# A change to a kernel

A Trainium2 kernel in raw Bass. Each change is traced through the code before it is run; then its result is given, and at the end why.

## The inputs

From the reference program:

~~~python
D_MODEL = 1024
BATCH = 1
SEQ = 256
DEPTH = 2
N_HEADS = 16
HEAD_DIM = D_MODEL // N_HEADS
ROPE_DIM = HEAD_DIM // 4
ROPE_THETA = 500000.0
NSA_KV_HEADS = 4
NSA_GROUP = N_HEADS // NSA_KV_HEADS
CMP_BLOCK = 32
CMP_STRIDE = 16
CMP_HIDDEN = 256
SEL_BLOCK = 64
SEL_TOPK = 16
WINDOW = 512
NSA_Q_CHUNK = 128
NSA_Q_DIM = N_HEADS * HEAD_DIM
NSA_KV_DIM = NSA_KV_HEADS * HEAD_DIM
NSA_IN = NSA_Q_DIM + 6 * NSA_KV_DIM + 3 * N_HEADS
MOBA_BLOCK = 256
MOBA_TOPK = 3
MOBA_Q_CHUNK = 64
D_FF = -(-8 * D_MODEL // (3 * 256)) * 256
ALPHA = (2 * DEPTH) ** 0.25
BETA = (8 * DEPTH) ** -0.25
N_NSA = (DEPTH + 1) // 2
N_MOBA = DEPTH // 2
LN_EPS = 1e-5
LARGE = 1e30
kernel_name = 'hybrid_nsa_moba_deepnorm'
~~~

The reference program's inputs, by name, type and shape:

~~~text
x: float32 [1, 256, 1024]
positions: int32 [1, 256]
nsa_w_in: float32 [1, 1024, 2608]
nsa_w_o: float32 [1, 1024, 1024]
nsa_ck_pos: float32 [1, 32, 64]
nsa_ck_w1: float32 [1, 2048, 256]
nsa_ck_w2: float32 [1, 256, 64]
nsa_cv_pos: float32 [1, 32, 64]
nsa_cv_w1: float32 [1, 2048, 256]
nsa_cv_w2: float32 [1, 256, 64]
moba_w_in: float32 [1, 1024, 3072]
moba_w_o: float32 [1, 1024, 1024]
ffn_wg: float32 [2, 1024, 2816]
ffn_wu: float32 [2, 1024, 2816]
ffn_wd: float32 [2, 2816, 1024]
ln1_g: float32 [2, 1024]
ln1_b: float32 [2, 1024]
ln2_g: float32 [2, 1024]
ln2_b: float32 [2, 1024]
~~~

## The kernel

This version passes the check below. Parts that the changes do not touch are left out, as marked.

~~~python
import math
from contextlib import ExitStack
import numpy as np
import concourse.bass as bass
from concourse import mybir
S = 256
D = 1024
HD = 64
NH = 16
KV = 4
HALF = 2
P = 128
KT = D // P
FF = 2816
FC = 256
NFC = FF // FC
CB = 32
CS = 16
NCMP = (S - CB) // CS + 1
HID = 256
ROPE = HD // 4
THETA = 500000.0
ALPHA = (2 * 2) ** 0.25
EPS = 1e-5
SCALE = HD ** -0.5
NEG = -1e30
UNIT = 2048
SLOTS = 3
NSA_CHUNKS = 5
MOBA_CHUNKS = 6
U_NSA = 0
U_WO0 = U_NSA + 2 * NSA_CHUNKS
U_FF0 = U_WO0 + 4
U_MOBA = U_FF0 + 3 * NFC
U_WO1 = U_MOBA + 2 * MOBA_CHUNKS
U_FF1 = U_WO1 + 4
UNITS = U_FF1 + 3 * NFC
NSA_JOBS = 16
MOBA_JOBS = 8
JOBS = NSA_JOBS + MOBA_JOBS
def build(nc, x_rows, x_cols, stream, w_gates, w1, w2, cpos, positions, norms, out):
# ... lines 42 to 45 left out
    ALU = mybir.AluOpType
    ACT = mybir.ActivationFunctionType
    AX = mybir.AxisListType
    with ExitStack() as ctx:
        def sb(name, shape, dt=f32):
            return ctx.enter_context(nc.sbuf_tensor(name, shape, dt))
        def sem(name):
            return ctx.enter_context(nc.semaphore(name))
        raw = sb("raw", [P, SLOTS, UNIT])
        w_hi = sb("w_hi", [P, SLOTS, UNIT], f32r)
        w_lo = sb("w_lo", [P, SLOTS, UNIT], f32r)
# ... lines 57 to 70 left out
        e_cmp = arena[:, 7168:7680].rearrange("p (h n c) -> p h n c", h=HALF, c=16)
# ... lines 72 to 74 left out
        h_hi = sb("h_hi", [P, HALF, 2, P], f32r)
        h_lo = sb("h_lo", [P, HALF, 2, P], f32r)
        last_hi = sb("last_hi", [P, HALF, 2, P], f32r)
        last_lo = sb("last_lo", [P, HALF, 2, P], f32r)
# ... lines 79 to 81 left out
        w2k_sb = sb("w2k_sb", [P, 2, 2, HD])
        w2v_sb = sb("w2v_sb", [P, 2, HD])
        wg_raw = sb("wg_raw", [P, KT, 48])
        wg_hi = sb("wg_hi", [P, KT, 48], f32r)
        wg_lo = sb("wg_lo", [P, KT, 48], f32r)
        cpos_sb = sb("cpos_sb", [P, 2, CS])
        kcz = sb("kcz", [P, KV, 2, 16])
        vcz = blocks_mem[:, 0:1024].rearrange("p (b n d) -> p b n d", b=2, d=HD)
        cmp_stat = sb("cmp_stat", [P, 4, HALF * NH])
# ... lines 91 to 94 left out
        pos_i = sb("pos_i", [P, HALF], i32)
# ... lines 96 to 113 left out
        ps = ctx.enter_context(nc.psum_tensor("ps", [P, 8, 512], f32))
        raw_in = [sem(f"raw_in{s}") for s in range(SLOTS)]
        hi_ready = sem("hi_ready")
        lo_ready = sem("lo_ready")
        w_used = sem("w_used")
        xT_in = [sem(f"xT_in{q}") for q in range(4)]
        first_in = sem("first_in")
        first_hi = sem("first_hi")
        first_lo = sem("first_lo")
        warm = sem("warm")
        x_in = sem("x_in")
        small_in = sem("small_in")
        w1_in = sem("w1_in")
# ... lines 127 to 129 left out
        a_lo_ready = sem("a_lo_ready")
# ... lines 131 to 148 left out
        s_cmp_ready = sem("s_cmp_ready")
# ... lines 150 to 168 left out
        h_hi_ready = sem("h_hi_ready")
        h_lo_ready = sem("h_lo_ready")
# ... lines 171 to 179 left out
        SMALL = 6
        A_X, A_O0, A_N0, A_N1, A_O1 = 4, 12, 16, 20, 28
        KC, VC, Q0, Q1, KS, KW, MQ0, MQ1, MK0, MK1 = range(10)
        X_QUARTERS = ((0, 0), (1, 0), (0, 1), (1, 1))
        def nsa_job(i):
            t, branch = i // 2, i % 2
            s = branch * KV + t // 2
            return t, s, (128 * s + 64, 128 * s), branch == 0, branch == 1
        def moba_job(i):
            return i, i, (192 * i, 192 * i + 64), True, True
        NSA = dict(jobs=NSA_JOBS, job=nsa_job, j0=0, a0=A_X, u=U_WO0)
        MOBA = dict(jobs=MOBA_JOBS, job=moba_job, j0=NSA_JOBS, a0=A_N1, u=U_WO1)
        MOBA_BANKS = [0, 2, 0, 2, 6, 6]
        SUM_BANK = [0, 4, 0, 4]
        acc_flat = ps[:, :, :].rearrange("p b n -> p (b n)")
        x_cols_raw = twice[:, :, :, :, :].rearrange("p h g t d -> p h (g t d)")
        def x_quarter(of, q):
            half, part = X_QUARTERS[q]
            return of[:, half, 512 * part:512 * (part + 1)]
# ... lines 199 to 201 left out
        hT_ps = ps[:, 2, :].rearrange("p (h t r) -> p h t r", h=HALF, t=2)
        def out_ps(t):
            return ps[:, 6 + t % 2, 0:S].rearrange("p (h r) -> p h r", h=HALF)
        win_ps = ps[:, 2:4, :].rearrange("p b (t r) -> p (b t) r", r=S)
        def set_target(k, lo, hi):
            if k in (Q0, Q1, MQ0, MQ1):
                i = k % 2 if k >= MQ0 else k - Q0
                return qT[lo:hi, 4 * i:4 * i + 4, :]
            i = (k - KS) if k < MQ0 else k - MK0
            return kz[lo:hi, 4 * i:4 * i + 4, lo // HD, :]
        @block.sync
        def _(sp):
            def load_x(q):
                sp.dma_start(x_quarter(x_cols_raw, q), x_quarter(x_cols, q)).then_inc(xT_in[q], 16)
            load_x(0)
            sp.dma_start(raw[:, 0, 0:UNIT // 2], stream[0, :, 0:UNIT // 2]).then_inc(first_in, 16)
            load_x(1)
            sp.dma_start(raw[:, 0, UNIT // 2:UNIT], stream[0, :, UNIT // 2:UNIT]).then_inc(raw_in[0], 16)
            load_x(2)
            load_x(3)
            for s in range(1, SLOTS):
                sp.dma_start(raw[:, s, :], stream[s]).then_inc(raw_in[s], 16)
                if s == 1:
                    sp.dma_start(pos_i[:, :], positions).then_inc(small_in, 16)
                    sp.dma_start(wg_raw[:, :, :], w_gates).then_inc(small_in, 16)
                    sp.dma_start(cpos_sb[:, :, :], cpos).then_inc(small_in, 16)
                    sp.dma_start(w2k_sb[:, :, 0, :], w2[:, 0, :, :]).then_inc(small_in, 16)
                    sp.dma_start(w2k_sb[:, :, 1, :], w2[:, 0, :, :]).then_inc(small_in, 16)
                    sp.dma_start(w2v_sb[:, :, :], w2[:, 1, :, :]).then_inc(small_in, 16)
            with sp.Fori(1, UNITS // SLOTS) as t:
                for s in range(SLOTS):
                    sp.wait_ge(lo_ready, (t - 1) * SLOTS + s + 1)
                    unit = stream[bass.ds(t * SLOTS + s, 1), :, :].rearrange("a p n -> (a p) n")
                    sp.dma_start(raw[:, s, :], unit).then_inc(raw_in[s], 16)
            for part in range(4):
                sp.wait_ge(x_ready, 12 + part + 1)
                half, at = part // 2, slice(512 * (part % 2), 512 * (part % 2 + 1))
                sp.dma_start(out[half, :, at], x[:, half, at]).then_inc(stored, 16)
            sp.wait_ge(stored, 16 * 4)
        @block.gpsimd
        def _(gp):
            steps = [0]
            def link(ins):
                steps[0] += 1
                ins.then_inc(g_step, 1)
                gp.wait_ge(g_step, steps[0])
            nc.gpsimd.memset(minus_half[:, :], -0.5).then_inc(warm, 1)
            freqs = np.power(np.float32(THETA), -np.arange(0, ROPE, 2, dtype=np.float32) / np.float32(ROPE))
            for j in range(ROPE // 2):
                nc.gpsimd.memset(inv[:, j:j + 1], float(freqs[j]))
                nc.gpsimd.memset(inv[:, 8 + j:9 + j], float(freqs[j]))
            nc.gpsimd.memset(phase[:, :, 0:8], 0.0)
            nc.gpsimd.memset(phase[:, 0, 8:16], 0.25)
            nc.gpsimd.memset(phase[:, 1, 8:16], math.pi / 2)
            nc.gpsimd.memset(row_ok[:, :], 1.0)
            nc.gpsimd.memset(own_head[:, :], 1.0)
            nc.gpsimd.memset(causal[:, :, :], 0.0)
            nc.gpsimd.memset(cmp_mask[:, :, :], 0.0)
            nc.gpsimd.memset(hidT[:, :, :, :, :], 0.0)
            nc.gpsimd.memset(kcz[:, :, :, :], 0.0)
            nc.gpsimd.memset(ident_b[:, :], 0.0)
            link(nc.gpsimd.memset(ident[:, :], 0.0))
            for m in (ident, ident_b):
                nc.gpsimd.affine_select(out=m[:, :], in_=m[:, :], compare_op=ALU.not_equal, fill=1.0, base=0,
                                        pattern=[[-1, P]], channel_multiplier=1)
            nc.gpsimd.affine_select(out=causal[:, :, :], in_=causal[:, :, :], compare_op=ALU.is_ge, fill=NEG,
                                    base=0, pattern=[[0, 2], [-1, P]], channel_multiplier=1)
            nc.gpsimd.affine_select(out=cmp_mask[:, :, :], in_=cmp_mask[:, :, :], compare_op=ALU.is_ge, fill=NEG,
                                    base=1 - CB, pattern=[[P, HALF], [-CS, 16]], channel_multiplier=1)
            nc.gpsimd.affine_select(out=row_ok[:, :], in_=row_ok[:, :], compare_op=ALU.is_ge, fill=0.0,
                                    base=1 - CB, pattern=[[P, HALF]], channel_multiplier=1)
            link(nc.gpsimd.affine_select(out=own_head[:, :], in_=own_head[:, :], compare_op=ALU.is_ge, fill=0.0,
                                         base=0, pattern=[[-16, 8]], channel_multiplier=1))
            nc.gpsimd.affine_select(out=own_head[:, :], in_=own_head[:, :], compare_op=ALU.is_ge, fill=0.0,
                                    base=15, pattern=[[16, 8]], channel_multiplier=-1).then_inc(consts, 1)
            nc.gpsimd.memset(kz[:, :, :, :], 0.0).then_inc(consts, 1)
            def load_gain(l):
                gp.dma_start(gain[:, 0, :], norms[l, 0:1, :].to_broadcast([P, D])).then_inc(gain_in, 16)
                gp.dma_start(gain[:, 1, :], norms[l, 1:2, :].to_broadcast([P, D])).then_inc(gain_in, 16)
            def roots(l):
                for half in range(HALF):
                    gp.wait_ge(var_ready, 2 * l + half + 1)
                    link(nc.gpsimd.tensor_scalar(var_eps[:, l, half:half + 1], mean_var[:, l, half, 1:2],
                                                 1.0, EPS, ALU.mult, ALU.add))
                    nc.gpsimd.tensor_tensor(rstd[:, l, half:half + 1], var_eps[:, l, half:half + 1],
                                            minus_half[:, :], ALU.pow).then_inc(rstd_ready, 1)
                if l < 3:
                    gp.wait_ge(x_ready, 4 * (l + 1))
                    load_gain(l + 1)
            load_gain(0)
            gp.wait_ge(hid_done, 1)
            nc.gpsimd.memset(values, 0.0).then_inc(v_zero, 1)
            roots(0)
            gp.wait_ge(pv_done, NSA_JOBS)
            nc.gpsimd.memset(values, 0.0).then_inc(v_zero, 1)
            roots(1)
            roots(2)
            roots(3)
        @block.scalar
        def _(act):
            units = [0]
            def copy(dst, src, scale=1.0):
                return nc.scalar.activation(dst, src, ACT.Copy, scale=scale)
            def round_unit(s, arrived, used):
                act.wait_ge(raw_in[s], arrived)
                if used is not None:
                    act.wait_ge(w_used, used)
                copy(w_hi[:, s, :], raw[:, s, :]).then_inc(hi_ready, 1)
            def round_to(end):
                for u in range(units[0], end):
                    round_unit(u % SLOTS, 16 * (u // SLOTS + 1), u - SLOTS + 1 if u >= SLOTS else None)
                units[0] = max(units[0], end)
            def write_twice(b, lo, hi):
                for t in range(2):
                    last = copy(twice[:, :, lo:hi, t, :],
                                rows[:, b, :, HD * lo:HD * hi].rearrange("p h (g d) -> p h g d", d=HD))
                return last
            def copy_set(k):
                act.wait_ge(turned, k + 1)
                if k == Q0:
                    act.wait_ge(consts, 2)
                copy(set_target(k, 0, HD), (win_ps if k == KW else set_ps)[0:HD]).then_inc(set_a, 1)
            act.wait_ge(warm, 1)
            copy(cmp_stat[:, 3, 0:1], minus_half[:, :])
            def x_hi(q):
                act.wait_ge(xT_in[q], 16)
                copy(x_quarter(a_hi_flat, q), x_quarter(x_cols_raw, q)).then_inc(a_hi_ready, 1)
            x_hi(0)
            act.wait_ge(first_in, 16)
            copy(w_hi[:, 0, 0:UNIT // 2], raw[:, 0, 0:UNIT // 2]).then_inc(first_hi, 1)
            x_hi(1)
            act.wait_ge(raw_in[0], 16)
            copy(w_hi[:, 0, UNIT // 2:UNIT], raw[:, 0, UNIT // 2:UNIT]).then_inc(hi_ready, 1)
            units[0] = 1
            x_hi(2)
            x_hi(3)
            round_to(2)
            act.wait_ge(angles_ready, 1)
            nc.scalar.activation(ang[:, 2], ang[:, 1], ACT.Sin).then_inc(sincos_ready, 1)
            round_to(3)
            def load_w1(piece):
                at = slice(CS // 2 * (piece % 2), CS // 2 * (piece % 2 + 1))
                act.dma_start(w1_sb[:, piece // 2, at], w1[:, piece // 2, at]).then_inc(w1_in, 16)
            load_w1(0)
            act.wait_ge(small_in, 16 * SMALL)
            copy(wg_hi[:, :, :], wg_raw[:, :, :]).then_inc(wg_hi_ready, 1)
            round_to(4)
            load_w1(1)
            act.wait_ge(w_used, 2)
            copy(rows[:, 0, :, :], ps[:, 0:2, :]).then_inc(evac, 1)
            round_to(5)
            load_w1(2)
            act.wait_ge(evac, 1)
            act.wait_ge(a_lo_ready, A_X)
            write_twice(0, 4, 8)
            act.wait_ge(roped, 1)
            write_twice(0, 0, 4).then_inc(twice_ready, 1)
            round_to(6)
            load_w1(3)
            act.wait_ge(w_used, 4)
            copy(rows[:, 1, :, :], ps[:, 2:4, :], SCALE).then_inc(evac, 1)
            round_to(8)
            act.wait_ge(w_used, 6)
            copy(rows[:, 0, :, :], ps[:, 0:2, :], SCALE).then_inc(evac, 1)
            copy_set(Q0)
            round_to(9)
# ... lines 368 to 375 left out
            round_to(10)
            act.wait_ge(w_used, 8)
            copy(rows[:, 1, :, :], ps[:, 2:4, :]).then_inc(evac, 1)
            copy_set(Q1)
            act.wait_ge(roped, 4)
# ... lines 381 to 385 left out
            round_to(11)
            act.wait_ge(s_cmp_ready, 1)
            nc.scalar.activation(e_cmp[:, :, :, :], e_cmp[:, :, :, :], ACT.Exp).then_inc(e_cmp_ready, 1)
            round_to(12)
            act.wait_ge(e_cmpT_done, 1)
            copy(e_cmpT, ps[:, 0, :].rearrange("p (b h r) -> p b h r", b=2, h=HALF)).then_inc(e_cmpT_ready, 1)
            copy_set(KS)
            copy_set(KW)
            act.dma_start(x[:, :, :], x_rows).then_inc(x_in, 16)
            round_to(U_WO0 + 2)
            def attend(jobs, job, j0, a0, u, evacuate_values):
                def exp(i):
                    b = i % 2
                    act.wait_ge(max_ready, j0 + i + 1)
                    if i >= 2:
                        act.wait_ge(pT_done, j0 + i - 1)
                    for half in range(HALF):
                        keys = P * (half + 1)
                        for h in range(2):
                            at = 2 * P * half + h * keys
                            last = nc.scalar.activation(probs[:, b, at:at + keys],
                                                        ps[:, 2 - 2 * half + b, h * keys:(h + 1) * keys], ACT.Exp,
                                                        bias=neg_max[:, j0 + i, half, h:h + 1],
                                                        accum_out=sums[:, j0 + i, half, h:h + 1])
                    last.then_inc(p_ready, 1)
                def outputs_hi(i):
                    act.wait_ge(pv_done, j0 + i + 1)
                    t = job(i)[0]
                    copy(a_hi[:, :, t, :], out_ps(t)).then_inc(a_hi_ready, 1)
                exp(0)
                exp(1)
                round_to(u + 2)
                evacuate_values()
                for i in range(jobs):
                    if i >= 2 and job(i - 2)[4]:
                        outputs_hi(i - 2)
                    if i == jobs - 2:
                        round_to(u + 3)
                    act.wait_ge(pT_done, j0 + i + 1)
                    if i >= 2:
                        act.wait_ge(pv_done, j0 + i - 1)
                    copy(probsT[:, i % 2, 0:512], ps[:, 4, :]).then_inc(pT_ready_a, 1)
                    if i + 2 < jobs:
                        exp(i + 2)
                round_to(u + 4)
                for i in range(jobs - 2, jobs):
                    if job(i)[4]:
                        outputs_hi(i)
            def norm_hi(l, u):
                round_to(u + 2)
                for half in range(HALF):
                    for part in range(2):
                        act.wait_ge(xT_done, 4 * l + 2 * half + part + 1)
                        copy(a_hi[:, half, 4 * part:4 * part + 4, :],
                             ps[:, 4 - SUM_BANK[l] + 2 * half + part, :].rearrange("p (k r) -> p k r", k=4)
                             ).then_inc(a_hi_ready, 1)
                    if half == 0:
                        round_to(u + 3)
            def ffn(u0, c0):
                last_chunk = NFC - 1
                def silu_of(c, whole):
                    act.wait_ge(w_used, whole)
                    nc.scalar.activation(silu[:, :, :], ps[:, 0:2, 0:FC], ACT.Silu).then_inc(silu_ready, 1)
                def hidden_hi(c):
                    act.wait_ge(hT_done, c0 + c + 1)
                    copy(last_hi[:, :, :, :] if c is last_chunk else h_hi[:, :, :, :], hT_ps).then_inc(h_hi_ready, 1)
                def round_in(c, j):
                    round_unit((u0 + j) % SLOTS, ((u0 + j) // SLOTS + 1) * 16 + c * 16, 3 * c + (u0 + j - 2))
                act.wait_ge(first_sums, u0 // U_FF1 + 1)
                nc.scalar.activation(silu[:, 0, :], ps[:, 0, 0:FC], ACT.Silu).then_inc(first_silu, 1)
                act.wait_ge(w_used, u0 + 2)
                nc.scalar.activation(silu[:, 1, :], ps[:, 1, 0:FC], ACT.Silu).then_inc(silu_ready, 1)
                round_to(u0 + 4)
                hidden_hi(0)
                round_to(u0 + 5)
                with act.Fori(1, NFC - 1) as c:
                    round_in(c, 2)
                    silu_of(c, 3 * c + (u0 + 1))
                    round_in(c, 3)
                    hidden_hi(c)
                    round_in(c, 4)
                units[0] = u0 + 3 * (NFC - 1) + 2
                c = last_chunk
                round_to(u0 + 3 * c + 3)
                silu_of(c, u0 + 3 * c + 1)
                hidden_hi(c)
                round_to(min(UNITS, u0 + 3 * c + 5))
            def nsa_values():
                act.wait_ge(w_used, U_WO0)
                act.wait_ge(v_zero, 1)
                copy(values[:, :, 0:1024].rearrange("p h (n t d) -> p h n t d", t=2, d=HD)[:, :, :, 1, :],
                     ps[:, 6:8, :].rearrange("p h (n d) -> p h n d", d=HD)).then_inc(evac, 1)
            def moba_values(n):
                act.wait_ge(w_used, U_MOBA + 2 * (4 + n) + 2)
                tiles = values[:, :, 768 * n:768 * (n + 1)].rearrange("p h (t c) -> p h t c", c=192)
                sums_of = ps[:, 6:8, :].rearrange("p h (t j d) -> p h t j d", j=2, d=HD)
                for j in range(2):
                    last = copy(tiles[:, :, :, 128 * j:128 * j + HD], sums_of[:, :, :, j, :])
                last.then_inc(evac, 1)
# ... lines 485 to 488 left out
            for n in range(MOBA_CHUNKS - 1):
                if 2 <= n:
                    copy_set(MQ0 + n - 2)
                round_to(min(U_MOBA + 2 * n + 4, U_WO1))
                act.wait_ge(w_used, U_MOBA + 2 * n + 2)
                b = n % 2
                if n in (2, 3):
                    act.wait_ge(turned, MQ0 + n - 1)
                if n < 4:
                    copy(rows[:, b, :, :], ps[:, 2 * b:2 * b + 2, :], SCALE if n < 2 else 1.0).then_inc(evac, 1)
                else:
                    act.wait_ge(v_zero, 2)
# ... lines 501 to 508 left out
        def _(dve):
            steps = [0]
            units = [0]
            def link(ins):
                steps[0] += 1
                ins.then_inc(v_step, 1)
                dve.wait_ge(v_step, steps[0])
            def step(ins):
                steps[0] += 1
                ins.then_inc(v_step, 1)
                return steps[0]
            def minus(dst, a, b):
                return nc.vector.tensor_tensor(dst, a, b, ALU.subtract)
            def rest_of_unit(s, rounded):
                dve.wait_ge(hi_ready, rounded)
                minus(w_lo[:, s, :], raw[:, s, :], w_hi[:, s, :].bitcast(f32)).then_inc(lo_ready, 1)
            def rest_to(end):
                for u in range(units[0], end):
                    rest_of_unit(u % SLOTS, u + 1)
                units[0] = max(units[0], end)
            def rotate(b, chunks, count, heads):
                dve.wait_ge(evac, chunks)
                r = rows[:, b, :, 0:heads * HD].rearrange("p h (n d) -> p h n d", d=HD)
                t, u = turn[:, 0, :, 0:heads, :], turn[:, 1, :, 0:heads, :]
                def wide(table, lo, hi):
                    return table[:, :, lo:hi].unsqueeze(2).to_broadcast([P, HALF, heads, hi - lo])
                nc.vector.tensor_tensor(t, r[:, :, :, 0:16], wide(cos2, 0, 16), ALU.mult)
                nc.vector.tensor_tensor(u[:, :, :, 0:8], r[:, :, :, 8:16], wide(sin2, 0, 8), ALU.mult)
                link(nc.vector.tensor_tensor(u[:, :, :, 8:16], r[:, :, :, 0:8], wide(sin2, 8, 16), ALU.mult))
                nc.vector.tensor_tensor(r[:, :, :, 0:16], t, u, ALU.add).then_inc(roped, 1)
                dve.wait_ge(roped, count)
            def copy_set(k):
                dve.wait_ge(turned, k + 1)
                nc.vector.tensor_copy(set_target(k, HD, P), (win_ps if k == KW else set_ps)[HD:P]).then_inc(set_v, 1)
            def x_lo(q):
                dve.wait_ge(a_hi_ready, q + 1)
                minus(x_quarter(a_lo_flat, q), x_quarter(x_cols_raw, q),
                      x_quarter(a_hi_flat, q).bitcast(f32)).then_inc(a_lo_ready, 1)
            def first_rest(part, rounded):
                at = slice(UNIT // 2 * part, UNIT // 2 * (part + 1))
                dve.wait_ge(rounded, 1)
                return minus(w_lo[:, 0, at], raw[:, 0, at], w_hi[:, 0, at].bitcast(f32))
            x_lo(0)
            first_rest(0, first_hi).then_inc(first_lo, 1)
            x_lo(1)
            first_rest(1, hi_ready).then_inc(lo_ready, 1)
            units[0] = 1
            x_lo(2)
            x_lo(3)
            rest_to(2)
            dve.wait_ge(small_in, 16 * SMALL)
            dve.wait_ge(consts, 1)
            link(nc.vector.tensor_copy(pos_f[:, :], pos_i[:, :]))
            link(nc.vector.tensor_tensor(ang[:, 0], pos_f[:, :].unsqueeze(2).to_broadcast([P, HALF, 16]),
                                         inv[:, :].unsqueeze(1).to_broadcast([P, HALF, 16]), ALU.mult))
            link(nc.vector.scalar_tensor_tensor(ang[:, 1], ang[:, 0], 1.0 / (2 * math.pi),
                                                phase[:, 0:1, :].to_broadcast([P, HALF, 16]), ALU.mult, ALU.add))
            ROUND = 1.5 * 2.0 ** 23
# ... lines 567 to 574 left out
            LIMIT = 3.1415925
            nc.vector.tensor_scalar(ang[:, 1], ang[:, 0], LIMIT, -LIMIT, ALU.min, ALU.max).then_inc(angles_ready, 1)
            rest_to(3)
            dve.wait_ge(wg_hi_ready, 1)
            minus(wg_lo[:, :, :], wg_raw[:, :, :], wg_hi[:, :, :].bitcast(f32)).then_inc(wg_lo_ready, 1)
            dve.wait_ge(sincos_ready, 1)
            nc.vector.tensor_copy(cos2[:, :, 0:8], ang[:, 2, :, 8:16])
# ... lines 582 to 619 left out
            last.then_inc(kv_cmp_ready, 1)
            dve.wait_ge(s_cmp_done, 1)
            link(nc.vector.tensor_tensor(
                e_cmp[:, :, :, :], ps[:, 1, :].rearrange("p (h n c) -> p h n c", h=HALF, c=16),
                cmp_mask[:, :, :].unsqueeze(2).to_broadcast([P, HALF, NH, 16]), ALU.add))
            link(nc.vector.tensor_reduce(cmp_stat[:, 0, :].rearrange("p (h n) -> p h n", h=HALF), e_cmp, AX.X, ALU.max))
            minus(e_cmp, e_cmp, cmp_stat[:, 0, :].rearrange("p (h n) -> p h n", h=HALF).unsqueeze(3).to_broadcast([P, HALF, NH, 16])).then_inc(s_cmp_ready, 1)
            rest_to(11)
            dve.wait_ge(e_cmp_ready, 1)
            link(nc.vector.tensor_reduce(cmp_stat[:, 1, :].rearrange("p (h n) -> p h n", h=HALF), e_cmp, AX.X, ALU.add))
            link(nc.vector.reciprocal(cmp_stat[:, 2, :], cmp_stat[:, 1, :]))
            dve.wait_ge(gates_ready, 1)
            by_head = cmp_stat[:, 2:4, :].rearrange("p s (h n) -> p s h n", h=HALF)
# ... lines 633 to 640 left out
            def attend(jobs, job, j0, a0, u):
                def row_maxima(i):
                    b = i % 2
                    dve.wait_ge(s_ready, j0 + i + 1)
                    for half in range(HALF):
                        keys = P * (half + 1)
                        last = nc.vector.tensor_reduce(
                            neg_max[:, j0 + i, half, :],
                            ps[:, 2 - 2 * half + b, 0:2 * keys].rearrange("p (h k) -> p h k", h=2), AX.X, ALU.max, negate=True)
                    last.then_inc(max_ready, 1)
                def scale_probs(i):
                    dve.wait_ge(p_ready, j0 + i + 1)
                    link(nc.vector.reciprocal(coef[:, j0 + i, :, :], sums[:, j0 + i, :, :]))
                    if j0 == 0:
                        t, branch = i // 2, i % 2
                        link(nc.vector.tensor_tensor(coef[:, i, :, :], coef[:, i, :, :],
                                                     gates[:, :, 2 * t:2 * t + 2, 1 + branch], ALU.mult))
                    for half in range(HALF):
                        keys = P * (half + 1)
                        for h in range(2):
                            at = slice(2 * P * half + h * keys, 2 * P * half + (h + 1) * keys)
                            last = nc.vector.tensor_scalar(probs[:, i % 2, at], probs[:, i % 2, at],
                                                           coef[:, j0 + i, half, h:h + 1], None, ALU.mult)
                    last.then_inc(p_scaled, 1)
                def outputs_lo(i):
                    t = job(i)[0]
                    dve.wait_ge(a_hi_ready, a0 + t + 1)
                    minus(a_lo[:, :, t, :], out_ps(t), a_hi[:, :, t, :].bitcast(f32)).then_inc(a_lo_ready, 1)
                row_maxima(0)
                row_maxima(1)
                scale_probs(0)
                rest_to(u + 2)
                for i in range(jobs):
                    if i >= 2 and job(i - 2)[4]:
                        outputs_lo(i - 2)
                    if i + 2 < jobs:
                        row_maxima(i + 2)
                    dve.wait_ge(pT_done, j0 + i + 1)
                    if i >= 2:
                        dve.wait_ge(pv_done, j0 + i - 1)
                    nc.vector.tensor_copy(probsT[:, i % 2, 512:768], ps[:, 5, 0:256]).then_inc(pT_ready_v, 1)
                    if i + 1 < jobs:
                        scale_probs(i + 1)
                    if i == jobs - 2:
                        rest_to(u + 3)
                rest_to(u + 4)
                for i in range(jobs - 2, jobs):
                    if job(i)[4]:
                        outputs_lo(i)
            def norm(l, u, a0):
                def quarter_sums(half, part):
                    if half == 1 and (part == 1 or l % 2 == 0):
                        dve.wait_ge(w_used, u - 1 + part)
                    else:
                        dve.wait_ge(sums_done, 5 * (l // 2) + 2 * (l % 2) + 2 * half + part + 1)
                def add_residual(half, part):
                    at = slice(512 * part, 512 * (part + 1))
                    quarter_sums(half, part)
                    return step(nc.vector.scalar_tensor_tensor(x[:, half, at], x[:, half, at], ALPHA,
                                                               ps[:, SUM_BANK[l] + 2 * half + part, :], ALU.mult, ALU.add))
                def quarter_statistics(half, part):
                    dve.wait_ge(v_step, add_residual(half, part))
                    return step(nc.vector.bn_stats(bn[:, part, :], x[:, half, 512 * part:512 * (part + 1)]))
                def last_quarter_statistics(half):
                    dve.wait_ge(v_step, quarter_statistics(half, 1))
                    nc.vector.bn_aggr(mean_var[:, l, half, :], bn[:, :, :].rearrange("p a b -> p (a b)")).then_inc(var_ready, 1)
                    dve.wait_ge(var_ready, 2 * l + half + 1)
                def finish(half):
                    for part in range(2):
                        at = slice(512 * part, 512 * (part + 1))
                        last = step(nc.vector.scalar_tensor_tensor(x[:, half, at], x[:, half, at], mean_var[:, l, half, 0:1],
                                                                   gain[:, 0, at], ALU.subtract, ALU.mult))
                    dve.wait_ge(rstd_ready, 2 * l + half + 1)
                    dve.wait_ge(v_step, last)
                    for part in range(2):
                        at = slice(512 * part, 512 * (part + 1))
                        nc.vector.scalar_tensor_tensor(x[:, half, at], x[:, half, at], rstd[:, l, half:half + 1],
                                                       gain[:, 1, at], ALU.mult, ALU.add).then_inc(x_ready, 1)
                def columns_lo(half, part):
                    dve.wait_ge(a_hi_ready, a0 + 2 * half + part + 1)
                    minus(a_lo[:, half, 4 * part:4 * part + 4, :],
                          ps[:, 4 - SUM_BANK[l] + 2 * half + part, :].rearrange("p (k r) -> p k r", k=4),
                          a_hi[:, half, 4 * part:4 * part + 4, :].bitcast(f32)).then_inc(a_lo_ready, 1)
                dve.wait_ge(gain_in, 32 * (l + 1))
                if l == 0:
                    dve.wait_ge(x_in, 16)
                quarter_statistics(0, 0)
                last_quarter_statistics(0)
                finish(0)
                if l < 3:
                    rest_to(u + 1)
                quarter_statistics(1, 0)
                if l < 3:
                    columns_lo(0, 0)
                    columns_lo(0, 1)
                    rest_to(u + 2)
                last_quarter_statistics(1)
                finish(1)
                if l < 3:
                    columns_lo(1, 0)
                    columns_lo(1, 1)
            def ffn(u0, c0):
                last_chunk = NFC - 1
                def hidden(c):
                    dve.wait_ge(silu_ready, c0 + c + 1)
                    nc.vector.tensor_tensor(h_rows[:, :, :], silu[:, :, :], ps[:, 0:2, FC:2 * FC],
                                            ALU.mult).then_inc(h_ready, 1)
                def hidden_lo(c):
                    dve.wait_ge(h_hi_ready, c0 + c + 1)
                    hi, lo = (last_hi[:, :, :, :], last_lo[:, :, :, :]) if c is last_chunk else (h_hi[:, :, :, :], h_lo[:, :, :, :])
                    minus(lo, hT_ps, hi.bitcast(f32)).then_inc(h_lo_ready, 1)
                def rest_in(c, j):
                    rest_of_unit((u0 + j) % SLOTS, 3 * c + (u0 + j + 1))
                dve.wait_ge(first_silu, u0 // U_FF1 + 1)
                nc.vector.tensor_tensor(h_rows[:, 0, :], silu[:, 0, :], ps[:, 0, FC:2 * FC], ALU.mult).then_inc(first_h, 1)
                dve.wait_ge(silu_ready, c0 + 1)
                nc.vector.tensor_tensor(h_rows[:, 1, :], silu[:, 1, :], ps[:, 1, FC:2 * FC], ALU.mult).then_inc(h_ready, 1)
                rest_to(u0 + 4)
                hidden_lo(0)
                rest_to(u0 + 5)
                with dve.Fori(1, NFC - 1) as c:
                    rest_in(c, 2)
                    hidden(c)
                    rest_in(c, 3)
                    hidden_lo(c)
                    rest_in(c, 4)
                units[0] = u0 + 3 * (NFC - 1) + 2
                c = last_chunk
                rest_to(u0 + 3 * c + 3)
                hidden(c)
                hidden_lo(c)
                rest_to(min(UNITS, u0 + 3 * c + 4))
            attend(**NSA)
            norm(0, U_FF0, A_O0)
            rest_to(U_FF0 + 3)
            ffn(U_FF0, 0)
            rest_to(U_MOBA + 1)
# ... lines 778 to 794 left out
        def _(pe):
            def product(dst, hi, lo, m_hi, m_lo, start, stop):
                nc.tensor.matmul(dst, hi, m_hi, start=start, stop=False)
                nc.tensor.matmul(dst, hi, m_lo, start=False, stop=False)
                return nc.tensor.matmul(dst, lo, m_hi, start=False, stop=stop)
            def rows_by_weights(u, unit, half, bank, tiles=range(4)):
                s = u % SLOTS
                for k in tiles:
                    at = slice(512 * k, 512 * (k + 1))
                    kt = 4 * unit + k
                    last = product(ps[:, bank, :], a_hi[:, half, kt, :], a_lo[:, half, kt, :],
                                   w_hi[:, s, at], w_lo[:, s, at], start=kt == 0, stop=kt == KT - 1)
                return last
            def chunk(u, banks, count=None, last_use=True):
                for unit in range(2):
                    pe.wait_ge(lo_ready, (u if count is None else count) + unit + 1)
                    for half in range(HALF):
                        last = rows_by_weights(u + unit, unit, half, banks[half])
                    last.then_inc(w_used, 1)
            def values_product(u, unit, halves):
                pe.wait_ge(lo_ready, u + unit + 1)
                for half in halves:
                    last = rows_by_weights(u + unit, unit, half, 6 + half)
                if 1 in halves:
                    last.then_inc(w_used, 1)
            def turn_x(l, half):
                for part in range(2):
                    pe.wait_ge(x_ready, 4 * l + 2 * half + part + 1)
                    for k in range(4 * part, 4 * part + 4):
                        at = 512 * (4 - SUM_BANK[l]) + 1024 * half + P * k
                        last = nc.tensor.transpose(acc_flat[:, at:at + P], x[:, half, P * k:P * (k + 1)], ident[:, :])
                    last.then_inc(xT_done, 1)
            def first_chunk(u, ready, l):
                for half in range(HALF):
                    if half == 1:
                        turn_x(l, half)
                    for unit in range(2):
                        pe.wait_ge(a_lo_ready, ready + 2 * half + unit + 1)
                        pe.wait_ge(lo_ready, u + unit + 1)
                        last = rows_by_weights(u + unit, unit, half, half)
                        if half == 1:
                            last.then_inc(w_used, 1)
                    if half == 0 and l % 2 == 0:
                        last.then_inc(first_sums, 1)
            def set_free(k):
                if k > Q0:
                    pe.wait_ge(set_a, k - 2)
                pe.wait_ge(set_v, k)
            def turn_rows(k, b):
                for t in range(4):
                    for half in range(HALF):
                        last = nc.tensor.transpose(set_ps[:, t, P * half:P * (half + 1)],
                                                   rows[:, b, half, P * t:P * (t + 1)], ident[:, :])
                last.then_inc(turned, 1)
            def turn_twice(g0, dst):
                for g in range(KV):
                    for half in range(HALF):
                        last = nc.tensor.transpose(dst[:, g, P * half:P * (half + 1)],
                                                   twice[:, half, g0 + g, :, :].rearrange("p t d -> p (t d)"), ident[:, :])
                last.then_inc(turned, 1)
            for part, split in ((0, first_lo), (1, lo_ready)):
                pe.wait_ge(split, 1)
                for half in range(HALF):
                    pe.wait_ge(a_lo_ready, half + 1)
                    last = rows_by_weights(0, 0, half, half, tiles=range(2 * part, 2 * part + 2))
            last.then_inc(w_used, 1)
            pe.wait_ge(lo_ready, 2)
            for half in range(HALF):
                pe.wait_ge(a_lo_ready, 2 + half + 1)
                last = rows_by_weights(1, 1, half, half)
            last.then_inc(w_used, 1)
            chunk(2, (2, 3))
            pe.wait_ge(consts, 1)
            pe.wait_ge(twice_ready, 1)
            turn_twice(0, set_ps)
            turn_twice(4, ps[:, 6:8, :].rearrange("p b (t r) -> p (b t) r", r=S))
            pe.wait_ge(evac, 1)
# ... lines 872 to 956 left out
            def weigh_values(job, j0, i, a0):
# ... lines 958 to 961 left out
                if t >= 2 and first:
                    pe.wait_ge(a_lo_ready, a0 + t - 1)
                dst = ps[:, 6 + t % 2, 0:S]
                if j0 == 0 and first:
# ... lines 966 to 974 left out
            def attend(jobs, job, j0, a0, u):
                for i in range(jobs):
                    if i + 2 < jobs:
                        scores(job, j0, i + 2)
                    else:
                        if i == jobs - 2:
                            pe.wait_ge(lo_ready, u + 1)
                            pe.wait_ge(a_lo_ready, a0 + 4)
                            pe.wait_ge(p_ready, j0 + jobs - 1)
                        half = i - (jobs - 2)
                        last = rows_by_weights(u, 0, half, 2 * half)
                        if half == 1:
                            last.then_inc(w_used, 1)
                    turn_probs(j0 + i)
                    if i == 1:
                        pe.wait_ge(evac, NSA_CHUNKS + (MOBA_CHUNKS if j0 > 0 else 0))
                        if j0 == 0:
                            pe.wait_ge(e_cmpT_ready, 1)
                    if i >= 1:
                        weigh_values(job, j0, i - 1, a0)
                weigh_values(job, j0, jobs - 1, a0)
            def output_weights(u, a0, l):
                for half in range(HALF):
                    for unit, tiles, c in ((1, 0, 1), (2, 1, 0), (3, 1, 1)):
                        pe.wait_ge(lo_ready, u + unit + 1)
                        if unit == 2:
                            pe.wait_ge(a_lo_ready, a0 + 8)
# ... lines 1002 to 1009 left out
                def down_part(s, half, k, hi, lo, start, stop, c):
                    at = slice(1024 * k + 512 * c, 1024 * k + 512 * (c + 1))
                    return product(ps[:, 4 + 2 * half + c, :], hi[:, half, k, :], lo[:, half, k, :],
                                   w_hi[:, s, at], w_lo[:, s, at], start=start, stop=stop)
                def down(s, start):
                    for half in range(HALF):
                        for k in range(2):
                            for c in range(2):
                                last = down_part(s, half, k, h_hi, h_lo, start and k == 0, False, c)
                    last.then_inc(w_used, 1)
                def turn_hidden(c):
                    pe.wait_ge(h_ready, c0 + c + 1)
                    for half in range(HALF):
                        for t in range(2):
                            last = nc.tensor.transpose(hT_ps[:, half, t, :], h_rows[:, half, P * t:P * (t + 1)], ident[:, :])
                    last.then_inc(hT_done, 1)
                def step(c):
                    chunk(u0 + 2, (0, 1), count=3 * c + (u0 - 1))
                    pe.wait_ge(h_lo_ready, c0 + c)
                    pe.wait_ge(lo_ready, 3 * c + (u0 + 2))
                    down((u0 + 1) % SLOTS, False)
                    turn_hidden(c)
# ... lines 1032 to 1103 left out
def _unit(block):
    return block.reshape(-1, P, block.shape[-1]).transpose(1, 0, 2).reshape(P, -1)
def _columns(w, lo, hi):
    return [_unit(w[512 * i:512 * (i + 1), lo:hi]) for i in range(2)]
def _output(w):
    cols = [_columns(w, 512 * c, 512 * (c + 1)) for c in range(2)]
    return [cols[c][tiles] for tiles in range(2) for c in range(2)]
def _network(wg, wu, wd):
    units = []
    for c in range(NFC):
        at = slice(FC * c, FC * (c + 1))
        units += _columns(np.concatenate([wg[:, at], wu[:, at]], axis=1), 0, 2 * FC)
        if c > 0:
            units.append(_unit(wd[FC * (c - 1):FC * c]))
    units.append(_unit(wd[FC * (NFC - 1):]))
    return units
def kernel(x, positions, nsa_w_in, nsa_w_o, nsa_ck_pos, nsa_ck_w1, nsa_ck_w2, nsa_cv_pos, nsa_cv_w1, nsa_cv_w2,
# ... lines 1121 to 1126 left out
    part = [w_in[:, kv + 256 * i:kv + 256 * (i + 1)] for i in range(6)]
    chunks = [np.concatenate([part[0], part[1]], axis=1), w_in[:, 0:512], w_in[:, 512:1024],
              np.concatenate([part[2], part[4]], axis=1), np.concatenate([part[3], part[5]], axis=1)]
    units = [u for c in chunks for u in _columns(c, 0, 512)]
# ... lines 1131 to 1136 left out
    def halves(w):
        return w.reshape(2, CS, HD, -1).transpose(0, 2, 1, 3).reshape(P, CS, -1)
# ... lines 1139 to 1153 left out
    for name, value in arrays.items():
        arrays[name] = np.ascontiguousarray(value)
        ins[name] = nc.dram_tensor(name, arrays[name].shape, mybir.dt.from_np(arrays[name].dtype),
                                   kind="ExternalInput").ap()
    out = nc.dram_tensor("out", [HALF, P, D], mybir.dt.float32, kind="ExternalOutput").ap()
# ... lines 1159 to 1163 left out
~~~

## The check

Each version is built for the chip and then run in the instruction-level simulator with its race detector on. The run must end, and the outputs must be finite and agree with the reference within bounds. A version can fail by a data race, a semaphore race, a deadlock, NaN or inf, wrong values, a read of memory that it has not written, or a refusal by the build. The simulator fills memory that was never written with NaN and refuses most reads of bytes that still belong to an earlier tile.

## Change 1, to the kernel above

~~~diff
--- before.py
+++ after.py
@@ -117,7 +117,7 @@
         lo_ready = sem("lo_ready")
         w_used = sem("w_used")
         xT_in = [sem(f"xT_in{q}") for q in range(4)]
-        first_in = sem("first_in")
+        first_in = [sem(f"first_in{u}") for u in range(2)]
         first_hi = sem("first_hi")
         first_lo = sem("first_lo")
         warm = sem("warm")
@@ -213,21 +213,24 @@
         def _(sp):
             def load_x(q):
                 sp.dma_start(x_quarter(x_cols_raw, q), x_quarter(x_cols, q)).then_inc(xT_in[q], 16)
+            def load_half(u, part):
+                at = slice(UNIT // 2 * part, UNIT // 2 * (part + 1))
+                sp.dma_start(raw[:, u, at], stream[u, :, at]).then_inc(first_in[u] if part == 0 else raw_in[u], 16)
             load_x(0)
-            sp.dma_start(raw[:, 0, 0:UNIT // 2], stream[0, :, 0:UNIT // 2]).then_inc(first_in, 16)
+            load_half(0, 0)
             load_x(1)
-            sp.dma_start(raw[:, 0, UNIT // 2:UNIT], stream[0, :, UNIT // 2:UNIT]).then_inc(raw_in[0], 16)
+            load_half(0, 1)
             load_x(2)
+            load_half(1, 0)
             load_x(3)
-            for s in range(1, SLOTS):
-                sp.dma_start(raw[:, s, :], stream[s]).then_inc(raw_in[s], 16)
-                if s == 1:
-                    sp.dma_start(pos_i[:, :], positions).then_inc(small_in, 16)
-                    sp.dma_start(wg_raw[:, :, :], w_gates).then_inc(small_in, 16)
-                    sp.dma_start(cpos_sb[:, :, :], cpos).then_inc(small_in, 16)
-                    sp.dma_start(w2k_sb[:, :, 0, :], w2[:, 0, :, :]).then_inc(small_in, 16)
-                    sp.dma_start(w2k_sb[:, :, 1, :], w2[:, 0, :, :]).then_inc(small_in, 16)
-                    sp.dma_start(w2v_sb[:, :, :], w2[:, 1, :, :]).then_inc(small_in, 16)
+            load_half(1, 1)
+            sp.dma_start(pos_i[:, :], positions).then_inc(small_in, 16)
+            sp.dma_start(wg_raw[:, :, :], w_gates).then_inc(small_in, 16)
+            sp.dma_start(cpos_sb[:, :, :], cpos).then_inc(small_in, 16)
+            sp.dma_start(w2k_sb[:, :, 0, :], w2[:, 0, :, :]).then_inc(small_in, 16)
+            sp.dma_start(w2k_sb[:, :, 1, :], w2[:, 0, :, :]).then_inc(small_in, 16)
+            sp.dma_start(w2v_sb[:, :, :], w2[:, 1, :, :]).then_inc(small_in, 16)
+            sp.dma_start(raw[:, 2, :], stream[2]).then_inc(raw_in[2], 16)
             with sp.Fori(1, UNITS // SLOTS) as t:
                 for s in range(SLOTS):
                     sp.wait_ge(lo_ready, (t - 1) * SLOTS + s + 1)
@@ -326,19 +329,25 @@
             def x_hi(q):
                 act.wait_ge(xT_in[q], 16)
                 copy(x_quarter(a_hi_flat, q), x_quarter(x_cols_raw, q)).then_inc(a_hi_ready, 1)
+            def half_hi(u, part):
+                at = slice(UNIT // 2 * part, UNIT // 2 * (part + 1))
+                if part == 0:
+                    act.wait_ge(first_in[u], 16)
+                else:
+                    act.wait_ge(raw_in[u], 16)
+                copy(w_hi[:, u, at], raw[:, u, at]).then_inc(first_hi if part == 0 else hi_ready, 1)
             x_hi(0)
-            act.wait_ge(first_in, 16)
-            copy(w_hi[:, 0, 0:UNIT // 2], raw[:, 0, 0:UNIT // 2]).then_inc(first_hi, 1)
+            half_hi(0, 0)
             x_hi(1)
-            act.wait_ge(raw_in[0], 16)
-            copy(w_hi[:, 0, UNIT // 2:UNIT], raw[:, 0, UNIT // 2:UNIT]).then_inc(hi_ready, 1)
-            units[0] = 1
+            half_hi(0, 1)
             x_hi(2)
+            half_hi(1, 0)
             x_hi(3)
-            round_to(2)
+            half_hi(1, 1)
+            units[0] = 2
+            round_to(3)
             act.wait_ge(angles_ready, 1)
             nc.scalar.activation(ang[:, 2], ang[:, 1], ACT.Sin).then_inc(sincos_ready, 1)
-            round_to(3)
             def load_w1(piece):
                 at = slice(CS // 2 * (piece % 2), CS // 2 * (piece % 2 + 1))
                 act.dma_start(w1_sb[:, piece // 2, at], w1[:, piece // 2, at]).then_inc(w1_in, 16)
@@ -442,13 +451,12 @@
                     if half == 0:
                         round_to(u + 3)
             def ffn(u0, c0):
-                last_chunk = NFC - 1
                 def silu_of(c, whole):
                     act.wait_ge(w_used, whole)
                     nc.scalar.activation(silu[:, :, :], ps[:, 0:2, 0:FC], ACT.Silu).then_inc(silu_ready, 1)
-                def hidden_hi(c):
+                def hidden_hi(c, hi=h_hi):
                     act.wait_ge(hT_done, c0 + c + 1)
-                    copy(last_hi[:, :, :, :] if c is last_chunk else h_hi[:, :, :, :], hT_ps).then_inc(h_hi_ready, 1)
+                    copy(hi[:, :, :, :], hT_ps).then_inc(h_hi_ready, 1)
                 def round_in(c, j):
                     round_unit((u0 + j) % SLOTS, ((u0 + j) // SLOTS + 1) * 16 + c * 16, 3 * c + (u0 + j - 2))
                 act.wait_ge(first_sums, u0 // U_FF1 + 1)
@@ -465,10 +473,10 @@
                     hidden_hi(c)
                     round_in(c, 4)
                 units[0] = u0 + 3 * (NFC - 1) + 2
-                c = last_chunk
+                c = NFC - 1
                 round_to(u0 + 3 * c + 3)
                 silu_of(c, u0 + 3 * c + 1)
-                hidden_hi(c)
+                hidden_hi(c, last_hi)
                 round_to(min(UNITS, u0 + 3 * c + 5))
             def nsa_values():
                 act.wait_ge(w_used, U_WO0)
@@ -544,18 +552,20 @@
                 dve.wait_ge(a_hi_ready, q + 1)
                 minus(x_quarter(a_lo_flat, q), x_quarter(x_cols_raw, q),
                       x_quarter(a_hi_flat, q).bitcast(f32)).then_inc(a_lo_ready, 1)
-            def first_rest(part, rounded):
+            def half_lo(u, part):
                 at = slice(UNIT // 2 * part, UNIT // 2 * (part + 1))
-                dve.wait_ge(rounded, 1)
-                return minus(w_lo[:, 0, at], raw[:, 0, at], w_hi[:, 0, at].bitcast(f32))
+                dve.wait_ge(first_hi if part == 0 else hi_ready, u + 1)
+                minus(w_lo[:, u, at], raw[:, u, at],
+                      w_hi[:, u, at].bitcast(f32)).then_inc(first_lo if part == 0 else lo_ready, 1)
             x_lo(0)
-            first_rest(0, first_hi).then_inc(first_lo, 1)
+            half_lo(0, 0)
             x_lo(1)
-            first_rest(1, hi_ready).then_inc(lo_ready, 1)
-            units[0] = 1
+            half_lo(0, 1)
             x_lo(2)
+            half_lo(1, 0)
             x_lo(3)
-            rest_to(2)
+            half_lo(1, 1)
+            units[0] = 2
             dve.wait_ge(small_in, 16 * SMALL)
             dve.wait_ge(consts, 1)
             link(nc.vector.tensor_copy(pos_f[:, :], pos_i[:, :]))
@@ -623,7 +633,8 @@
                 e_cmp[:, :, :, :], ps[:, 1, :].rearrange("p (h n c) -> p h n c", h=HALF, c=16),
                 cmp_mask[:, :, :].unsqueeze(2).to_broadcast([P, HALF, NH, 16]), ALU.add))
             link(nc.vector.tensor_reduce(cmp_stat[:, 0, :].rearrange("p (h n) -> p h n", h=HALF), e_cmp, AX.X, ALU.max))
-            minus(e_cmp, e_cmp, cmp_stat[:, 0, :].rearrange("p (h n) -> p h n", h=HALF).unsqueeze(3).to_broadcast([P, HALF, NH, 16])).then_inc(s_cmp_ready, 1)
+            minus(e_cmp, e_cmp, cmp_stat[:, 0, :].rearrange("p (h n) -> p h n", h=HALF).unsqueeze(3)
+                  .to_broadcast([P, HALF, NH, 16])).then_inc(s_cmp_ready, 1)
             rest_to(11)
             dve.wait_ge(e_cmp_ready, 1)
             link(nc.vector.tensor_reduce(cmp_stat[:, 1, :].rearrange("p (h n) -> p h n", h=HALF), e_cmp, AX.X, ALU.add))
@@ -740,15 +751,13 @@
                     columns_lo(1, 0)
                     columns_lo(1, 1)
             def ffn(u0, c0):
-                last_chunk = NFC - 1
                 def hidden(c):
                     dve.wait_ge(silu_ready, c0 + c + 1)
                     nc.vector.tensor_tensor(h_rows[:, :, :], silu[:, :, :], ps[:, 0:2, FC:2 * FC],
                                             ALU.mult).then_inc(h_ready, 1)
-                def hidden_lo(c):
+                def hidden_lo(c, hi=h_hi, lo=h_lo):
                     dve.wait_ge(h_hi_ready, c0 + c + 1)
-                    hi, lo = (last_hi[:, :, :, :], last_lo[:, :, :, :]) if c is last_chunk else (h_hi[:, :, :, :], h_lo[:, :, :, :])
-                    minus(lo, hT_ps, hi.bitcast(f32)).then_inc(h_lo_ready, 1)
+                    minus(lo[:, :, :, :], hT_ps, hi[:, :, :, :].bitcast(f32)).then_inc(h_lo_ready, 1)
                 def rest_in(c, j):
                     rest_of_unit((u0 + j) % SLOTS, 3 * c + (u0 + j + 1))
                 dve.wait_ge(first_silu, u0 // U_FF1 + 1)
@@ -765,10 +774,10 @@
                     hidden_lo(c)
                     rest_in(c, 4)
                 units[0] = u0 + 3 * (NFC - 1) + 2
-                c = last_chunk
+                c = NFC - 1
                 rest_to(u0 + 3 * c + 3)
                 hidden(c)
-                hidden_lo(c)
+                hidden_lo(c, last_hi, last_lo)
                 rest_to(min(UNITS, u0 + 3 * c + 4))
             attend(**NSA)
             norm(0, U_FF0, A_O0)
@@ -805,7 +814,7 @@
                     last = product(ps[:, bank, :], a_hi[:, half, kt, :], a_lo[:, half, kt, :],
                                    w_hi[:, s, at], w_lo[:, s, at], start=kt == 0, stop=kt == KT - 1)
                 return last
-            def chunk(u, banks, count=None, last_use=True):
+            def chunk(u, banks, count=None):
                 for unit in range(2):
                     pe.wait_ge(lo_ready, (u if count is None else count) + unit + 1)
                     for half in range(HALF):
@@ -852,17 +861,13 @@
                         last = nc.tensor.transpose(dst[:, g, P * half:P * (half + 1)],
                                                    twice[:, half, g0 + g, :, :].rearrange("p t d -> p (t d)"), ident[:, :])
                 last.then_inc(turned, 1)
-            for part, split in ((0, first_lo), (1, lo_ready)):
-                pe.wait_ge(split, 1)
-                for half in range(HALF):
-                    pe.wait_ge(a_lo_ready, half + 1)
-                    last = rows_by_weights(0, 0, half, half, tiles=range(2 * part, 2 * part + 2))
-            last.then_inc(w_used, 1)
-            pe.wait_ge(lo_ready, 2)
-            for half in range(HALF):
-                pe.wait_ge(a_lo_ready, 2 + half + 1)
-                last = rows_by_weights(1, 1, half, half)
-            last.then_inc(w_used, 1)
+            for u in range(2):
+                for part, split in ((0, first_lo), (1, lo_ready)):
+                    pe.wait_ge(split, u + 1)
+                    for half in range(HALF):
+                        pe.wait_ge(a_lo_ready, 2 * u + half + 1)
+                        last = rows_by_weights(u, u, half, half, tiles=range(2 * part, 2 * part + 2))
+                last.then_inc(w_used, 1)
             chunk(2, (2, 3))
             pe.wait_ge(consts, 1)
             pe.wait_ge(twice_ready, 1)
~~~

### Trace

1. Inventory, in the diff's order.
- Semaphores: `first_in` becomes a list of two.
- SP prologue: `load_half(u, part)` replaces the split loads of slot 0 and the whole load of slot 1. The order is now x0, (0,0), x1, (0,1), x2, (1,0), x3, (1,1), six small loads, `raw[:, 2, :]`.
- ACT prologue: `half_hi` for units 0 and 1, `units[0] = 2`, and `round_to(3)` moved ahead of the `Sin`.
- ACT `ffn`: `hidden_hi` takes its target as an argument, and the local `last_chunk` goes.
- DVE prologue: `half_lo` for units 0 and 1, with `rest_to(2)` dropped.
- DVE: one line of `e_cmp` is wrapped.
- DVE `ffn`: `hidden_lo` takes hi and lo as arguments.
- PE: `chunk` loses the parameter `last_use`.
- PE prologue: one loop over u and part replaces two separate blocks.

2. SP loads. For u=0 the slices are 0:1024 on `first_in[0]` and 1024:2048 on `raw_in[0]`. For u=1 they are the same on `first_in[1]` and `raw_in[1]`. All 2048 columns of slot 1 are still written. Could two DMAs in flight share a semaphore? `first_in[1]` has one DMA in the whole run. `raw_in[1]` gets 16 from the second half, and its next increment is the Fori load at t=1, s=1, which SP issues after `lo_ready` reaches (1-1)*3+1+1 = 2. That value comes from `half_lo(1, 1)`, which waits `hi_ready` 2, which ACT raises only after its own `raw_in[1]` wait for 16. The second increment therefore follows the first wait. The Trainium skill's page on DMA says that only the full 16 means all data landed; both halves are waited for at 16 separately, so the possibly unordered finish of the two halves does no harm.

3. Counts of `raw_in[1]` later. For u=4, `round_unit` waits 16*(4//3+1) = 32: 16 from the prologue half and 16 from t=1. For u=7 it is 48. In the FFN, `round_in` uses the same per-slot multiples. One increment per slot in the prologue is kept, so these totals agree.

4. The small loads count six: pos, gates, cpos, w2k twice, w2v. `16 * SMALL` = 96 is still reached. `raw[:, 2, :]` is issued after them, as before, and no SP wait precedes it.

5. ACT prologue. `half_hi(0,0)` raises `first_hi` to 1 and `half_hi(0,1)` raises `hi_ready` to 1. Then `half_hi(1,0)` raises `first_hi` to 2 and `half_hi(1,1)` raises `hi_ready` to 2. Next, `units[0] = 2` makes `round_to(3)` handle only u=2: `raw_in[2]` at 16, no `w_used` wait, `hi_ready` 3. Then `round_to(4)` waits `raw_in[0]` 32 and `w_used` 1. No unit is skipped or rounded twice. The `x_hi` calls keep order 0..3, so `a_hi_ready` rises to 4 as before.

6. Does moving `round_to(3)` before the `Sin` make a cycle? ACT there waits only for `raw_in[2]`, whose DMA has no wait. DVE reaches `angles_ready` through `small_in` and `consts` on the printed path, without needing `hi_ready` 3, and asks for it only in `rest_to(3)` afterwards. GpSimd's path to `consts` shows only its own `g_step` waits. Lines 567 to 574, inside the angle arithmetic, are not shown but are unchanged. The printed waits form no cycle.

7. DVE prologue. `half_lo(u, 0)` waits `first_hi` u+1 and `half_lo(u, 1)` waits `hi_ready` u+1: 1, 1, 2, 2. Each single producer is ACT, so value 2 belongs to unit 1 alone. The bytes subtracted are `raw[:, u, at]` and `w_hi[:, u, at]`, both written at the same u and at. `first_lo` ends at 2 and `lo_ready` at 2. `units[0] = 2` makes the later `rest_to(3)` do u=2 with `hi_ready` 3. The removed `rest_to(2)` waited `hi_ready` 2, and `half_lo(1, 1)` keeps that wait.

8. Is reloading raw slot 1 safe against `half_lo(1, 0)`? The reload needs `lo_ready` 2, raised by the later DVE instruction `half_lo(1, 1)`. Between them sits `x_lo(3)`. The Trainium skill calls the VectorE queue strict FIFO, and says the next operation does not start until the pipe empties, except one that is not held, which starts earlier. Beyond the FIFO, PE also waits `first_lo` 2, but the reload does not depend on PE. The read by `half_lo(1, 0)` lies two full instructions earlier, each a 1024-column or 512-column stream, and the increment comes at the completion of the last. An in-order stream cannot finish its third instruction while the first still reads. No hazard follows here.

9. PE prologue. For u=0: `first_lo` 1, halves with `a_lo_ready` 1 and 2, tiles 0 and 1; then `lo_ready` 1, tiles 2 and 3; `w_used` 1. For u=1: `first_lo` 2, `a_lo_ready` 3 for half 0 and 4 for half 1, tiles 0 and 1 giving kt 4 and 5; then `lo_ready` 2, kt 6 and 7; `w_used` 2. `X_QUARTERS` puts (0,1) third and (1,1) fourth, so quarter 2 holds half 0's kt 4..7 and quarter 3 half 1's, which match counts 3 and 4. `start` is true only at kt 0, `stop` at kt 7, on banks 0 and 1. Every kt is added once per bank, and the two banks' groups interleave without sharing a zero region.

10. Can PE's `a_lo_ready` 4 block something DVE needs? DVE reaches `x_lo(3)` after `half_lo(1, 0)`, which needs only ACT. ACT's prologue waits on DMA alone. The chain moves.

11. Reuse of `w_hi` slot 1. Unit 4 in `round_to(5)` waits `w_used` 2, raised by the last unit 1 matmul; matmuls complete in program order by the Trainium skill's page on TensorE. `w_lo` slot 1 is rewritten after `hi_ready` 5, which stands behind the same wait. The evacuation of banks 0 and 1 also waits `w_used` 2, so no bank is read mid-sum.

12. FFN arguments. In the old code `c is last_chunk` held only for the Python int 10; chunk 0 and the register c took `h_hi`. Now chunk 0 and the loop use the default `h_hi`/`h_lo`, and the tail passes `last_hi`, `last_lo`. The default names resolve at definition, after those tensors exist. Shapes [P, 2, 2, P] and `bitcast(f32)` are unchanged. PE's final product lies in omitted lines and is not altered.

13. `last_use` is not used in the body of `chunk`. A caller in omitted lines that passes it would raise an error; the printed callers, `chunk(2, (2, 3))` and the one in `step`, do not. Omitted uses of the bare `first_in` likewise cannot be seen; every printed use is converted. One extra semaphore is small, and no buffer grows.

14. Weighing. Counts, slots and accumulation flags all agree, and no printed line leads to a fault. The riskiest new access is PE's early read of half of slot 1, closed by `pe.wait_ge(split, u + 1)` with `first_lo` 2 from `half_lo(1, 0)`. The residual doubt is a hidden caller of `last_use`. The forecast is that the version passes.

Verdict before the run: it passes the check (chance of passing: 94 in 100).

### Result

The version passed the check.

## Why change 1 passed

A near version failed with a semaphore race:

~~~text
SemaphoreRace: Activation (I-219) waits for semaphore $110 first_in >= 16, which can be met by SP (I-53) (incremented it to 16) and also by SP (I-57) (incremented it to 32): on hardware the wait may pass after either.
~~~

From that version to this one:

~~~diff
--- before.py
+++ after.py
@@ -118,5 +118,5 @@
         w_used = sem("w_used")
         xT_in = [sem(f"xT_in{q}") for q in range(4)]
-        first_in = sem("first_in")
+        first_in = [sem(f"first_in{u}") for u in range(2)]
         first_hi = sem("first_hi")
         first_lo = sem("first_lo")
@@ -216,5 +216,5 @@
             def load_half(u, part):
                 at = slice(UNIT // 2 * part, UNIT // 2 * (part + 1))
-                sp.dma_start(raw[:, u, at], stream[u, :, at]).then_inc(first_in if part == 0 else raw_in[u], 16)
+                sp.dma_start(raw[:, u, at], stream[u, :, at]).then_inc(first_in[u] if part == 0 else raw_in[u], 16)
             load_x(0)
             load_half(0, 0)
@@ -333,5 +333,5 @@
                 at = slice(UNIT // 2 * part, UNIT // 2 * (part + 1))
                 if part == 0:
-                    act.wait_ge(first_in, 16 * (u + 1))
+                    act.wait_ge(first_in[u], 16)
                 else:
                     act.wait_ge(raw_in[u], 16)
~~~

The easiest place to break was the first-half load of two units. SP issues `load_half(0, 0)` and `load_half(1, 0)` with no wait between them, so both DMAs can be in flight together.

In the near version both added 16 to one `first_in`. The message says the wait `first_in >= 16` can be met by SP (I-53) and also by SP (I-57), which took it to 32. Those are the two `load_half(u, 0)` loads, the only printed instructions that add to `first_in`. ACT could then read `raw[:, 0, 0:1024]` before it had all landed.

Here `first_in = [sem(f"first_in{u}") for u in range(2)]` gives each load its own count, and `act.wait_ge(first_in[u], 16)` can be met only by its own DMA. The message shows a wait for less than the total of the loads in flight, and the Trainium skill's page on DMA gives the advice for that: one semaphore per in-flight slot, because engine completions of a later DMA can fill the count.

`raw_in[1]` is reused, but safely: its next load waits `lo_ready` 2, which follows `half_lo(1, 1)`, which follows ACT's wait for 16. `first_hi` and `first_lo` do count to 2 across units, yet each has one in-order compute engine as producer.

The trace in hindsight. Step 2 decided it: it asked whether two in-flight DMAs share a semaphore, and closed it with one DMA on `first_in[1]` and the `lo_ready` gate on `raw_in[1]`. Steps 5 and 7 give the counts, 1 and 2, rightly.

Step 10 is false in one phrase: ACT's prologue does not wait on DMA alone, since it first waits `warm`; GpSimd raises that with its first memset, behind no wait, so the chain still moves. Step 8 argued from the `lo_ready` 2 wait together with queue order and instruction lengths; the pass shows no race reported there, while the chip's behaviour is not run. Step 14 named PE's early read as the riskiest access; the near version's failure lay in the loads of step 2 instead.

Steps 6, 12 and 13 left doubts in omitted lines; the build and run passing settle those for `last_use` and bare `first_in`.

To carry over. When a split load is extended from one buffer to two with no wait between the DMAs, check that each in-flight DMA has its own semaphore, or that the wait takes the total of all of them, as `16 * SMALL` does on `small_in`, or that the next increment is ordered behind the earlier wait or behind the increments that wait counted.
